# A change to a kernel

A Trainium2 kernel in Tile for eight cores. Each change is traced through the code before it is run; then its result is given, and at the end why.

## The inputs

From the reference program:

~~~python
D_MODEL = 1024
BATCH = 1
SEQ = 1024
DEPTH = 1
CHUNK = 64
Q_BLOCK = 128
SB_HEADS = 8
SB_HEAD_DIM = 64
SB_WIDTH = SB_HEADS * SB_HEAD_DIM
DA_HEADS = 4
DA_HEAD_DIM = 64
DA_V_DIM = 2 * DA_HEAD_DIM
DA_QK_WIDTH = DA_HEADS * 2 * DA_HEAD_DIM
DA_V_WIDTH = DA_HEADS * DA_V_DIM
D_FF = 2816
N_SUB = 3
EPS = 1e-6
NEG = -1e30
IN_SIZES = (SB_WIDTH, SB_WIDTH, SB_WIDTH, DA_QK_WIDTH, DA_QK_WIDTH, DA_V_WIDTH, D_MODEL, D_MODEL)
IN_WIDTH = sum(IN_SIZES)
IN_SPLITS = tuple(int(v) for v in np.cumsum(IN_SIZES)[:-1])
kernel_name = "hybrid_stickbreak_diffattn_macaron_block"
_drawn_inputs = setup_float32
def setup_float32(seed: int = 0) -> dict:
    key = jax.random.key(0)
    ks = jax.random.split(key, 24)
    f32 = jnp.float32
    def dense(k, shape, fan_in):
        return jax.random.normal(k, shape, f32) * fan_in ** -0.5
    L, D, F = DEPTH, D_MODEL, D_FF
    return {
        "x": jax.random.normal(ks[0], (BATCH, SEQ, D), f32),
        "c": jax.random.normal(ks[1], (BATCH, D), f32),
        "w_ada": dense(ks[2], (L, D, N_SUB * 3 * D), D),
        "b_ada": 0.01 * jax.random.normal(ks[3], (L, N_SUB * 3 * D), f32),
        "norm_pre": 1.0 + 0.05 * jax.random.normal(ks[4], (L, N_SUB, D), f32),
        "norm_post": 1.0 + 0.05 * jax.random.normal(ks[5], (L, N_SUB, D), f32),
        "ffn1_w_gate": dense(ks[6], (L, D, F), D),
        "ffn1_w_up": dense(ks[7], (L, D, F), D),
        "ffn1_w_down": dense(ks[8], (L, F, D), F),
        "w_in": dense(ks[9], (L, D, IN_WIDTH), D),
        "da_lambda_q1": 0.1 * jax.random.normal(ks[10], (L, DA_HEAD_DIM), f32),
        "da_lambda_k1": 0.1 * jax.random.normal(ks[11], (L, DA_HEAD_DIM), f32),
        "da_lambda_q2": 0.1 * jax.random.normal(ks[12], (L, DA_HEAD_DIM), f32),
        "da_lambda_k2": 0.1 * jax.random.normal(ks[13], (L, DA_HEAD_DIM), f32),
        "da_subln": 1.0 + 0.05 * jax.random.normal(ks[14], (L, DA_V_DIM), f32),
        "w_branch_sb": dense(ks[15], (L, SB_WIDTH, D), SB_WIDTH),
        "w_branch_da": dense(ks[16], (L, DA_V_WIDTH, D), DA_V_WIDTH),
        "w_out": dense(ks[17], (L, D, D), D),
        "ffn2_w_gate": dense(ks[18], (L, D, F), D),
        "ffn2_w_up": dense(ks[19], (L, D, F), D),
        "ffn2_w_down": dense(ks[20], (L, F, D), F),
    }
def setup_float32(seed=0):
    import zlib
    import numpy as np
    out = dict(_drawn_inputs(seed))
    spreads = {}
    factors = {'b_ada': 3.752,
     'da_lambda_q1': 198.08,
     'da_subln': 3.326,
     'da_lambda_q2': 40.2,
     'da_lambda_k2': 8.0}
    for name, (base, spread) in spreads.items():
        noise = np.random.default_rng([zlib.crc32(name.encode()), seed]).standard_normal(out[name].shape)
        drawn = base * np.exp(spread * noise) if base else spread * noise
        out[name] = __import__('jax').numpy.asarray(drawn.astype(out[name].dtype))
    for name, factor in factors.items():
        out[name] = (out[name] * factor).astype(out[name].dtype)
    return out
def setup_inputs():
    return {k: jnp.asarray(v).astype(jnp.bfloat16) for k, v in setup_float32(0).items()}
~~~

## The kernel

This version passes the check below.

~~~python
from contextlib import ExitStack
from concourse import mybir
import concourse.bass as bass
from concourse.masks import make_identity
bf = mybir.dt.bfloat16
f32 = mybir.dt.float32
i32 = mybir.dt.int32
A = mybir.AluOpType
AF = mybir.ActivationFunctionType
AX = mybir.AxisListType
EIGHT = ("core_a", "core_b", "hbm")
EPS = 1e-6
CH = [(0, 512), (512, 256), (768, 256)]
MT = [(0, 128), (128, 128), (256, 96)]
NC = len(CH)
TL = [t // 8 for _, t in CH]
TO = [t // 8 for t, _ in CH]
PARTS = [[(0, t)] for t in TL]
MM = 0.27
def input_shard_spec():
    return {
        "c": (None, EIGHT),
        "w_ada": (None, EIGHT, None),
        "ffn1_w_gate": (None, None, EIGHT),
        "ffn1_w_up": (None, None, EIGHT),
        "ffn1_w_down": (None, EIGHT, None),
        "ffn2_w_gate": (None, None, EIGHT),
        "ffn2_w_up": (None, None, EIGHT),
        "ffn2_w_down": (None, EIGHT, None),
    }
class Weaver:
    def __init__(self):
        self.now = 0.0
        self.tasks = []
        self.events = {}
    def spawn(self, prio, gen, at=0.0):
        self.tasks.append([at, prio, len(self.tasks), gen, None])
    def fire(self, name, delay=0.0):
        self.events[name] = self.now + delay
    def run(self):
        while self.tasks:
            for t in self.tasks:
                if t[4] is not None and t[4] in self.events:
                    t[0] = max(t[0], self.events[t[4]])
                    t[4] = None
            free = [t for t in self.tasks if t[4] is None]
            assert free, [t[4] for t in self.tasks]
            first = min(t[0] for t in free)
            self.now = max(self.now, first)
            t = min((t for t in free if t[0] <= self.now), key=lambda t: (t[1], t[2]))
            try:
                y = next(t[3])
            except StopIteration:
                self.tasks.remove(t)
                continue
            if isinstance(y, str):
                t[4] = y
            else:
                self.now += y[0]
                t[0] = self.now + y[1]
def kernel(tc, ins, outs):
    nc = tc.nc
    fin = [[nc.dram_tensor(f"fin{c}_{h}", [8 * tn, 1024], bf) for h, (_, tn) in enumerate(PARTS[c])] for c in range(NC)]
    wv_ = Weaver()
    fire = wv_.fire
    E = mybir.EngineType
    es = ExitStack()
    with es:
        es.enter_context(tc.manual_schedule(engines={E.PE, E.Activation, E.DVE, E.Pool, E.SP}))
        keep = es.enter_context(tc.sbuf_pool(name="keep", bufs=1))
        tmp = es.enter_context(tc.sbuf_pool(name="tmp", bufs=1))
        ps_mm = es.enter_context(tc.psum_pool(name="ps_mm", bufs=2))
        ps_sc = es.enter_context(tc.psum_pool(name="ps_sc", bufs=2))
        ps_ex = es.enter_context(tc.psum_pool(name="ps_ex", bufs=1))
        ps_sm = es.enter_context(tc.psum_pool(name="ps_sm", bufs=1))
        def sm_tile(shape, dt=f32):
            return ps_sm.tile(list(shape), dt, name="smt", tag="sm")
        def mm_tile(shape=(128, 512), dt=f32):
            return ps_mm.tile(list(shape), dt, name="mmt", tag="mm")
        def ex_tile(shape=(128, 512), dt=f32):
            return ps_ex.tile(list(shape), dt, name="ext", tag="ex")
        def sc_tile(shape=(128, 1024), dt=f32):
            return ps_sc.tile(list(shape), dt, name="sct", tag="sc")
        W = [keep.tile([128, 8, CH[c][1]], bf, name=f"W{c}") for c in range(NC)]
        Z = [keep.tile([128, 8, CH[c][1]], bf, name=f"Z{c}") for c in range(NC)]
        Y = [keep.tile([128, 8, 2 * TL[c]], bf, name=f"Y{c}") for c in range(NC)]
        YS = [keep.tile([128, 8, 2 * TL[c]], bf, name=f"YS{c}") for c in range(NC)]
        U1s = [keep.tile([128, 8, TL[c]], bf, name=f"U1s{c}") for c in range(NC)]
        U2s = [keep.tile([128, 8, TL[c]], bf, name=f"U2s{c}") for c in range(NC)]
        hT = [keep.tile([128, 8, TL[c]], f32, name=f"hT{c}") for c in range(NC)]
        md0s = keep.tile([128, 16], f32, name="md0s")
        md0 = keep.tile([128, 8, 16], f32, name="md0")
        md1s = keep.tile([128, 56], f32, name="md1s")
        md1 = keep.tile([128, 8, 56], f32, name="md1")
        cc = es.enter_context(
            tc.collective(
                replica_groups=[list(range(8))],
                shared_outs=[t[:] for t in (*W, *Z, *Y, md0, md1)] + [f[:, :] for g in fin for f in g],
                sems=2 + 4 * NC + 2 * sum(len(p) for p in PARTS),
            )
        )
        sems = list(cc.sems)
        def send(dst, src, **kw):
            s = sems.pop()
            inc = cc.remote_dma_broadcast_einops(dst, src, remote_sem=s, **kw)
            cc.wait_inc(s, inc, acquire=[dst])
        last = {}
        def mm(*a, **k):
            last["pe"] = nc.tensor.matmul(*a, **k)
            return last["pe"]
        def load(out, in_, gate=None):
            d = nc.sync.dma_start(out=out, in_=in_)
            if gate is not None:
                tc.add_manual_dep(
                    d.ins,
                    gate.ins.name,
                    mybir.DependencyInfo(mybir.DependencyClass.Sync, mybir.DependencyReason.DATA),
                    reason="bulk load behind the exchanges",
                )
        p1 = tc.sbuf_pool(name="p1", bufs=1)
        p1p = p1.__enter__()
        wada0 = p1p.tile([128, 2048], bf, name="wada0")
        wada1 = p1p.tile([128, 7168], bf, name="wada1")
        rows = p1p.tile([128, 128], bf, name="rows")
        half = keep.tile([128, 1], f32, name="half")
        nc.vector.memset(half[:], 0.5)
        nc.vector.memset(rows[96:128, :], 0.0)
        nc.sync.dma_start(out=rows[120:121, :], in_=ins["c"][0:1, :])
        nc.sync.dma_start(out=rows[0:72, :], in_=ins["b_ada"][0].rearrange("(a p) -> a p", p=128))
        nc.sync.dma_start(out=wada0[:], in_=ins["w_ada"][0, :, 0:2048])
        nc.sync.dma_start(out=rows[72:96, :], in_=ins["norm_pre"][0].rearrange("v (a p) -> (v a) p", p=128))
        nc.sync.dma_start(out=rows[96:120, :], in_=ins["norm_post"][0].rearrange("v (a p) -> (v a) p", p=128))
        xt = [p1p.tile([128, 2, 1024], bf, name=f"xt{i}") for i in range(4)]
        xs = [xt[i // 2][:, i % 2, :] for i in range(8)]
        def load_x(i):
            load(xt[i][:], ins["x"][0, 256 * i : 256 * i + 256, :].rearrange("(a p) f -> p a f", p=128))
        load_x(0)
        load_x(1)
        def ffn_tiles(n):
            wg = keep.tile([128, 8, 352], bf, name=f"wg{n}", tag="wg")
            wu = keep.tile([128, 8, 352], bf, name=f"wu{n}", tag="wu")
            wd = keep.tile([128, 3, 1024], bf, name=f"wd{n}", tag="wd")
            return wg, wu, wd
        def load_ffn(n, w, i, gate=None):
            if i < 2:
                v = ins[f"ffn{n}_w_{'gate' if i == 0 else 'up'}"][0].rearrange("(k p) f -> p k f", p=128)
                load(w[i][:], v, gate)
            else:
                d = ins[f"ffn{n}_w_down"][0]
                load(w[2][:, 0:2, :], d[0:256, :].rearrange("(k p) f -> p k f", p=128), gate)
                load(w[2][0:96, 2, :], d[256:352, :], gate)
        w1 = ffn_tiles(1)
        load_ffn(1, w1, 0)
        pid = nc.sync.partition_id()
        o64 = pid * 64
        o128 = (pid // 2) * 128
        warm = keep.tile([128, 1], f32, name="warm")
        nc.scalar.activation(warm[:], half[:], AF.Tanh)
        ident = keep.tile([128, 128], bf, name="ident")
        make_identity(nc, ident[:])
        def rsqrt(out, x, n):
            t = tmp.tile([128, n], f32, name="rs_t", tag="rs_s" if n <= 64 else "rs_l", bufs=2 if n <= 64 else 1)
            nc.vector.tensor_scalar(out.bitcast(i32), x.bitcast(i32), -0.5, 1597463007.0, A.mult, A.add)
            for _ in range(2):
                yield 0.0, 0.5
                nc.vector.tensor_tensor(t[:], out, out, A.mult)
                nc.vector.scalar_tensor_tensor(t[:], t[:], -0.5, x, A.mult, A.mult)
                nc.vector.scalar_tensor_tensor(out, t[:], 1.5, out, A.add, A.mult)
        prow = mm_tile((128, 128), bf)
        nc.tensor.transpose(prow[:], rows[:], ident[:])
        cols = keep.tile([128, 128], f32, name="cols")
        nc.vector.tensor_copy(cols[:], prow[:])
        cs = keep.tile([128, 1], f32, name="cs")
        csb = keep.tile([128, 1], bf, name="csb")
        nc.scalar.activation(cs[:], cols[:, 120:121], AF.Tanh, scale=0.5)
        nc.vector.scalar_tensor_tensor(cs[:], cs[:], 1.0, cols[:, 120:121], A.add, A.mult)
        nc.vector.tensor_scalar(csb[:], cs[:], 0.5, None, A.mult)
        pm = ex_tile((128, 16))
        for j in range(16):
            mm(pm[:, j : j + 1], wada0[:, 128 * j : 128 * j + 128], csb[:], start=True, stop=True)
        g0 = nc.vector.tensor_copy(md0s[:], pm[:])
        send(md0[:], md0s[:], repeat="R p v -> S p R v")
        load_ffn(1, w1, 1, g0)
        load_x(2)
        load_x(3)
        load_ffn(1, w1, 2)
        def warm_pe(n):
            p = sm_tile((128, 512))
            for _ in range(n):
                nc.tensor.matmul(p[:], ident[:], wada0[:, 0:512], start=True, stop=True)
        xsq = [p1p.tile([128, 1024], bf, name=f"xsq{j}") for j in range(2)]
        rsx = []
        pt_turn = [0]
        def pt_tile():
            pt_turn[0] += 1
            if pt_turn[0] % 2:
                return mm_tile((128, 512), bf)
            return sc_tile((128, 512), bf)
        def x_squares(h):
            tiles = [CH[h][0] // 128 + i for i in range(CH[h][1] // 128)]
            ms = keep.tile([128, 4], f32, name=f"ms{h}")
            rs = keep.tile([128, 4], f32, name=f"rs{h}")
            n = len(tiles)
            for i in range(n):
                x_ = xs[tiles[i]]
                if h or i % 2 == 0:
                    nc.scalar.activation(xsq[0][:], x_, AF.Square, scale=1.0 / 32, accum_out=ms[:, i : i + 1])
                else:
                    nc.vector.tensor_tensor_reduce(xsq[1][:], x_, x_, 1.0 / 1024, 0.0, A.mult, A.add, ms[:, i : i + 1])
            if h:
                yield 0.0, 2.5
            nc.vector.tensor_scalar(ms[:, 0:n], ms[:, 0:n], EPS, None, A.add)
            yield from rsqrt(rs[:, 0:n], ms[:, 0:n], n)
            yield 0.0, 0.5
            for i in range(n):
                x_ = xs[tiles[i]]
                if i == 2:
                    nc.scalar.activation(x_, x_, AF.Copy, scale=rs[:, i : i + 1])
                else:
                    nc.vector.tensor_scalar(x_, x_, rs[:, i : i + 1], None, A.mult)
        def x_transposes(h, f):
            t0, T = CH[h]
            pt = pt_tile()
            for i in range(T // 128):
                nc.tensor.transpose(
                    pt[:, 128 * i : 128 * i + 128], xs[t0 // 128 + i][:, 128 * f : 128 * f + 128], ident[:]
                )
            if f % 2:
                nc.scalar.activation(
                    W[h][:, f, :], pt[:, 0:T], AF.Identity, scale=a0[:, f : f + 1], bias=s0[:, f : f + 1]
                )
            else:
                nc.vector.tensor_scalar(W[h][:, f, :], pt[:, 0:T], a0[:, f : f + 1], s0[:, f : f + 1], A.mult, A.add)
        warm_pe(10)
        for _ in x_squares(0):
            pass
        red0 = keep.tile([128, 16], f32, name="red0")
        nc.vector.tensor_reduce(red0[:], md0[:].rearrange("p r v -> p v r"), AX.X, A.add)
        a0 = keep.tile([128, 8], f32, name="a0")
        s0 = keep.tile([128, 8], f32, name="s0")
        nc.vector.tensor_tensor(s0[:], red0[:, 0:8], cols[:, 0:8], A.add)
        nc.vector.tensor_tensor(a0[:], red0[:, 8:16], cols[:, 8:16], A.add)
        nc.vector.scalar_tensor_tensor(a0[:], a0[:], 1.0, cols[:, 72:80], A.add, A.mult)
        for f in range(8):
            x_transposes(0, f)
        onesD = keep.tile([128, 128], bf, name="onesD")
        onesV = keep.tile([128, 128], bf, name="onesV")
        negm = keep.tile([128, 128], bf, name="negm")
        tab = keep.tile([128, 8, 4], f32, name="tab")
        sel = keep.tile([128, 4], f32, name="sel")
        B = keep.tile([128, 1024], f32, name="B")
        lqk = keep.tile([128, 4, 64], bf, name="lqk")
        subln = keep.tile([128, 1], bf, name="subln")
        coef = keep.tile([128, 1], f32, name="coef")
        sub = keep.tile([128, 1], f32, name="sub")
        def prep():
            for c in range(1, NC):
                yield from x_squares(c)
                yield 0.0, 2.5
                for f in range(8):
                    x_transposes(c, f)
                    if f % 2:
                        yield 0.3, 1.2
                fire(f"W{c}")
        xo = p1p.tile([128, 1024], bf, name="xo")
        wq = keep.tile([128, 8, 128], bf, name="wq")
        wk = keep.tile([128, 8, 128], bf, name="wk")
        wv = keep.tile([128, 8, 192], bf, name="wv")
        wga = keep.tile([128, 8, 1024], bf, name="wga", tag="wga")
        wgd = keep.tile([128, 8, 1024], bf, name="wgd")
        win = ins["w_in"][0].rearrange("(k p) n -> p k n", p=128)
        D = {}
        def loads():
            yield 0.0, 1.0
            for c in range(NC):
                load(
                    xo[TO[c] : TO[c] + TL[c], :],
                    ins["x"][0, bass.ds(pid * TL[c] + CH[c][0], TL[c]), :],
                    last["pe"],
                )
            fire("xo", 4.0)
            for h in range(4):
                load(wada1[:, 1792 * h : 1792 * h + 1792], ins["w_ada"][0, :, 2048 + 1792 * h : 3840 + 1792 * h], last["pe"])
                yield 0.0, 1.6
            fire("wada1", 2.5)
            for dst, off in (
                (wk[:, :, 0:64], o64 + 512),
                (wk[:, :, 64:128], o64 + 2048),
                (wq[:, :, 0:64], o64),
                (wq[:, :, 64:128], o64 + 1536),
                (wv[:, :, 0:64], o64 + 1024),
            ):
                load(dst, win[:, :, bass.ds(off, 64)], last["pe"])
                yield 0.0, 1.8
            load(wv[:, :, 64:192], win[:, :, bass.ds(o128 + 2560, 128)], last["pe"])
            yield 0.0, 1.8
            for t, off in ((wga, 3072), (wgd, 4096)):
                for k in range(0, 8, 2):
                    load(t[:, k : k + 2, :], win[:, k : k + 2, off : off + 1024], last["pe"])
                    yield 0.0, 1.9
            yield "p2"
            for n, w in (("w_branch_sb", D["wsb"]), ("w_branch_da", D["wda"])):
                for k in range(0, 4, 2):
                    load(w[:, k : k + 2], ins[n][0].rearrange("(k p) f -> p k f", p=128)[:, k : k + 2], last["pe"])
                    yield 0.0, 1.9
            yield f"ffn1{NC - 1}"
            D["w2"] = ffn_tiles(2)
            for i in range(3):
                load_ffn(2, D["w2"], i, last["pe"])
                yield 0.0, 2.5
            fire("w2", 2.0)
            yield "gA1"
            D["wo"] = keep.tile([128, 8, 1024], bf, name="wo", tag="wga")
            for k in range(0, 8, 2):
                load(
                    D["wo"][:, k : k + 2],
                    ins["w_out"][0].rearrange("(k p) f -> p k f", p=128)[:, k : k + 2],
                    last["pe"],
                )
            fire("wo", 4.0)
        def consts():
            nc.vector.memset(onesD[:], 1.0 / 1024)
            nc.vector.memset(onesV[:], 1.0 / 128)
            for j, n in enumerate(("da_lambda_q1", "da_lambda_k1", "da_lambda_q2", "da_lambda_k2")):
                nc.gpsimd.dma_start(out=lqk[:, j, :], in_=ins[n][0:1, :].to_broadcast([128, 64]))
            nc.gpsimd.dma_start(out=subln[:], in_=ins["da_subln"][0].rearrange("(p o) -> p o", o=1))
            yield 0.0, 0.0
            nc.gpsimd.memset(negm[:], 0.0)
            nc.gpsimd.affine_select(
                out=negm[:], in_=negm[:], compare_op=A.is_gt, fill=-1e30, base=0, pattern=[[1, 128]], channel_multiplier=-1
            )
            for r in range(8):
                nc.gpsimd.memset(tab[:, r, 0:1], -8.0 * 2.0 ** (-2.0 * (r // 2 + 1)))
                nc.gpsimd.memset(tab[:, r, 1:2], float(r % 2))
                nc.gpsimd.memset(tab[:, r, 2:3], float(1 - r % 2))
            nc.gpsimd.memset(tab[:, :, 3:4], 0.0)
            nc.gpsimd.iota(B[:].bitcast(i32), pattern=[[1, 1024]], base=-896, channel_multiplier=-1)
            yield 0.0, 6.0
            vpid = nc.vector.partition_id()
            nc.vector.tensor_copy(sel[:], tab[:, bass.ds(vpid, 1), :].rearrange("p o f -> p (o f)"))
            nc.scalar.activation(B[:], B[:].bitcast(i32), AF.Abs)
            yield 0.0, 1.5
            nc.vector.tensor_scalar(B[:], B[:], sel[:, 0:1], None, A.mult)
            nc.vector.memset(B[0:64, 960:1024], -8e30)
            lt = keep.tile([128, 64], f32, name="lt")
            ls = keep.tile([128, 2], f32, name="ls")
            for j in range(2):
                nc.vector.tensor_tensor_reduce(
                    lt[:], lqk[:, 2 * j, :], lqk[:, 2 * j + 1, :], 1.0, 0.0, A.mult, A.add, ls[:, j : j + 1]
                )
            yield 0.0, 1.0
            le = keep.tile([128, 2], f32, name="le")
            nc.scalar.activation(le[:], ls[:], AF.Exp)
            lam = keep.tile([128, 1], f32, name="lam")
            nc.vector.tensor_tensor(lam[:], le[:, 0:1], le[:, 1:2], A.subtract)
            nc.vector.tensor_scalar(lam[:], lam[:], 0.2, sel[:, 1:2], A.add, A.mult)
            nc.vector.tensor_tensor(coef[:], sel[:, 2:3], lam[:], A.subtract)
            nc.vector.tensor_scalar(sub[:], subln[:], 0.8, None, A.mult)
            fire("consts", 0.5)
        def own():
            yield "xo"
            px = ex_tile((128, 8, 128), bf)
            for f in range(8):
                nc.tensor.transpose(px[:, f, :], xo[:, 128 * f : 128 * f + 128], ident[:])
            for c in range(NC):
                nc.vector.tensor_copy(hT[c][:], px[:, :, TO[c] : TO[c] + TL[c]])
            yield 0.7, 0.0
        G, av, sv = [], [a0], [s0[:]]
        def modul():
            yield "xo"
            yield "wada1"
            pm1 = ex_tile((128, 56))
            for j in range(56):
                mm(pm1[:, j : j + 1], wada1[:, 128 * j : 128 * j + 128], csb[:], start=True, stop=True)
            nc.vector.tensor_copy(md1s[:], pm1[:])
            send(md1[:], md1s[:], repeat="R p v -> S p R v")
            yield 3.0, 4.0
            mdb = keep.tile([128, 56], f32, name="mdb")
            nc.vector.tensor_reduce(mdb[:], md1[:].rearrange("p r v -> p v r"), AX.X, A.add)
            nc.vector.tensor_tensor(mdb[:], mdb[:], cols[:, 16:72], A.add)
            def vec(v):
                return mdb[:, 8 * (v - 2) : 8 * (v - 2) + 8]
            for i in range(3):
                g = keep.tile([128, 8], f32, name=f"G{i}")
                nc.vector.scalar_tensor_tensor(
                    g[:], vec(3 * i + 2), 0.5, cols[:, 96 + 8 * i : 104 + 8 * i], A.mult, A.mult
                )
                G.append(g)
            for i in (1, 2):
                a = keep.tile([128, 8], f32, name=f"a{i}")
                nc.vector.scalar_tensor_tensor(
                    a[:], vec(3 * i + 1), 1.0, cols[:, 72 + 8 * i : 80 + 8 * i], A.add, A.mult
                )
                av.append(a)
                sv.append(vec(3 * i))
            fire("mod", 2.0)
        def swap():
            yield f"W{NC - 1}"
            yield "mod"
            p1.__exit__(None, None, None)
            p2 = es.enter_context(tc.sbuf_pool(name="p2", bufs=1, reuse_waits="tile"))
            D["p2"] = p2
            D["wsb"] = p2.tile([128, 4, 1024], bf, name="wsb")
            D["wda"] = p2.tile([128, 4, 1024], bf, name="wda")
            D["QT"] = p2.tile([128, 1024], bf, name="QT")
            D["KT"] = p2.tile([128, 1024], bf, name="KT")
            D["V"] = p2.tile([128, 8, 256], bf, name="V")
            fire("p2")
        def bc8(v, n):
            return v.rearrange("p (f o) -> p f o", o=1).to_broadcast([128, 8, n])
        def bct(v, n, m=8):
            return v.rearrange("p (o t) -> p o t", o=1).to_broadcast([128, m, n])
        def ffn(n, c, rhs, need, dst):
            for e in need:
                yield e
            wg, wu, wd = w1 if n == 1 else D["w2"]
            T = CH[c][1]
            parts = PARTS[c] if n == 2 else [(0, TL[c])]
            cost = T / 512 * MM
            hs = []
            for m0, m in MT:
                pg = mm_tile()
                for k in range(8):
                    mm(pg[0:m, 0:T], wg[:, k, m0 : m0 + m], rhs(k), start=k == 0, stop=k == 7)
                    if k == 3 and T > 256:
                        yield 4 * cost, 0.0
                th = tmp.tile([128, T], f32, name="th", bufs=2)
                nc.scalar.activation(th[0:m], pg[0:m, 0:T], AF.Tanh, scale=0.5)
                nc.vector.scalar_tensor_tensor(th[0:m], th[0:m], 1.0, pg[0:m, 0:T], A.add, A.mult)
                yield (4 if T > 256 else 8) * cost, 0.0
                pu = sc_tile((128, 512)) if n == 1 or c else mm_tile()
                for k in range(8):
                    mm(pu[0:m, 0:T], wu[:, k, m0 : m0 + m], rhs(k), start=k == 0, stop=k == 7)
                    if k == 3 and T > 256:
                        yield 4 * cost, 0.0
                hh = tmp.tile([128, T], bf, name="hh", bufs=3)
                nc.vector.scalar_tensor_tensor(hh[0:m], th[0:m], 0.5, pu[0:m, 0:T], A.mult, A.mult)
                hs.append(hh)
                yield (4 if T > 256 else 8) * cost, 0.0
            tn = parts[0][1]
            nb = 512 // (8 * tn)
            S = keep.tile([128, len(parts), 8, 8, tn], bf, name="S", tag="S")
            for h, (lo, _) in enumerate(parts):
                for f0 in range(0, 8, nb):
                    odd = (f0 // nb) % 2
                    pd = (mm_tile if odd or (n == 2 and c == 0) else sc_tile)((128, nb, 8, tn))
                    for b in range(nb):
                        f = f0 + b
                        for k, (m0, m) in enumerate(MT):
                            mm(
                                pd[:, b],
                                wd[0:m, k, 128 * f : 128 * f + 128],
                                hs[k][0:m].rearrange("p (s t) -> p s t", s=8)[:, :, lo : lo + tn],
                                start=k == 0,
                                stop=k == 2,
                            )
                    o = S[:, h, :, f0 : f0 + nb, :]
                    src = pd[:].rearrange("p b s t -> p s b t")
                    if odd or n == 1:
                        nc.scalar.copy(o, src)
                    else:
                        nc.vector.tensor_copy(o, src)
                    yield 3 * MM * nb * tn / 64, 0.0
                d = dst[:] if len(parts) == 1 else dst[:, :, 8 * lo : 8 * lo + 8 * tn]
                send(d, S[:, h].rearrange("p s f t -> p s (f t)"), rearrange="R p S n -> S p R n")
                fire(f"F{n}{c}{h}", 1.2 + 2.9 * tn / 64)
            fire(f"ffn{n}{c}")
        def psum_sum(R, n):
            p = ex_tile()
            for r in range(8):
                mm(p[:, 0:n], ident[:], R[:, r], start=r == 0, stop=r == 7)
            return p
        def meansq_mm(sq, tl):
            pss = sm_tile((128, tl))
            for f in range(8):
                mm(pss[:], onesD[:], sq[:, f, :], start=f == 0, stop=f == 7)
            ms = tmp.tile([128, tl], f32, name="msq", tag="msq", bufs=2)
            nc.vector.tensor_scalar(ms[:], pss[:], EPS, None, A.add)
            rs = tmp.tile([128, tl], f32, name="rsq", tag="rsq", bufs=2)
            yield 0.2, 0.4
            yield from rsqrt(rs[:], ms[:], tl)
            yield 0.0, 0.5
            return rs
        def square(src, scale, tl):
            sq = tmp.tile([128, 8, tl], bf, name="sq", tag="sq", bufs=3)
            nc.scalar.activation(sq[:].rearrange("p f t -> p (f t)"), src, AF.Square, scale=scale)
            return sq
        def post(p, i, h, scale, tl, out, cost):
            n = 8 * tl
            yg = tmp.tile([128, 8, tl], f32, name="yg", tag="yg", bufs=2)
            sq = square(p[:, 0:n], scale, tl)
            nc.vector.tensor_tensor(
                yg[:], p[:, 0:n].rearrange("p (f t) -> p f t", f=8), bc8(G[i][:], tl), A.mult
            )
            yield cost, 1.0
            rs = yield from meansq_mm(sq, tl)
            nc.vector.tensor_tensor(yg[:], yg[:], bct(rs[:], tl), A.mult)
            nc.vector.tensor_tensor(out, h, yg[:], A.add)
            yield 0.0, 1.2
        def pre(i, c, dst):
            tl = TL[c]
            sq = square(hT[c][:].rearrange("p f t -> p (f t)"), 1.0, tl)
            ua = tmp.tile([128, 8, tl], f32, name="ua", tag="ua", bufs=2)
            nc.gpsimd.tensor_tensor(ua[:], hT[c][:], bc8(av[i][:], tl), A.mult)
            yield 0.0, 0.9
            rs = yield from meansq_mm(sq, tl)
            nc.vector.tensor_tensor(ua[:], ua[:], bct(rs[:], tl), A.mult)
            nc.vector.tensor_tensor(dst[:], ua[:], bc8(sv[i], tl), A.add)
            yield 0.0, 0.9
        def rhs0(c):
            return lambda k: W[c][:, k, :]
        def rhsg(t, c):
            v = t[:].rearrange("p r (f t) -> p r f t", f=8)
            return lambda k: v[:, :, k, :]
        def exchange1(c):
            yield f"F1{c}0"
            yield "mod"
            p = psum_sum(Z[c], 8 * TL[c])
            yield from post(p, 0, hT[c][:], 1.0, TL[c], hT[c][:], 8 * MM * TL[c] / 64)
            yield from pre(1, c, U1s[c])
            send(W[c][:], U1s[c][:].rearrange("p f t -> p (f t)"), repeat="R p n -> S p R n")
            fire(f"U1s{c}")
            fire(f"U1{c}", 1.2 + 2.9 * TL[c] / 64)
        TG = [[keep.tile([128, 8 * TL[c]], f32, name=f"tg{c}{b}") for b in range(2)] for c in range(NC)]
        def gates(c):
            yield f"U1s{c}"
            for br, w in enumerate((wga, wgd)):
                pg = mm_tile()
                tl = TL[c]
                for f in range(8):
                    for k in range(8):
                        mm(
                            pg[:, f * tl : (f + 1) * tl],
                            w[:, k, 128 * f : 128 * f + 128],
                            U1s[c][:, k, :],
                            start=k == 0,
                            stop=k == 7,
                        )
                nc.scalar.activation(TG[c][br][:], pg[:, 0 : 8 * tl], AF.Tanh, scale=0.5)
                if br == 0:
                    fire(f"gA{c}", 0.0)
                yield 2.4 * tl / 64, 0.0
            fire(f"g{c}")
        def attention(c):
            t0, T = CH[c]
            nr = 128 // TL[c]
            nq = T // 128
            yield f"U1{c}"
            yield "p2"
            yield "consts"
            if c:
                yield f"attn{c - 1}"
            p2, QT, KT, V = D["p2"], D["QT"], D["KT"], D["V"]
            u = rhsg(W[c], c)
            Wv = W[c][:].rearrange("p r (f t) -> p f r t", f=8)
            def u_copy(i):
                uc = p2.tile([128, 8, nr, TL[c]], bf, name="uc", tag="row", bufs=4)
                nc.vector.tensor_copy(uc[:], Wv[:, :, nr * i : nr * i + nr, :])
                return uc
            ucs = [u_copy(0)]
            for w, dst, eng in ((wk, KT, 0), (wq, QT, 1)):
                p = mm_tile()
                for k in range(8):
                    mm(p[:, 0:T], w[:, k, :], u(k), start=k == 0, stop=k == 7)
                if eng:
                    nc.scalar.copy(dst[:, t0 : t0 + T], p[:, 0:T])
                else:
                    nc.vector.tensor_copy(dst[:, t0 : t0 + T], p[:, 0:T])
                yield 8 * MM * T / 512, 0.0
            def v_proj(i):
                uc = ucs.pop()
                if i + 1 < nq:
                    ucs.append(u_copy(i + 1))
                p = mm_tile((128, 192))
                for k in range(8):
                    mm(p[:], uc[:, k].rearrange("p r t -> p (r t)"), wv[:, k, :], start=k == 0, stop=k == 7)
                kt = t0 // 128 + i
                nc.vector.tensor_scalar(V[:, kt, 0:64], p[:, 0:64], sel[:, 2:3], None, A.mult)
                nc.vector.tensor_scalar(V[:, kt, 64:128], p[:, 0:64], sel[:, 1:2], None, A.mult)
                nc.scalar.copy(V[:, kt, 128:256], p[:, 64:192])
            def scores(i):
                qt = t0 // 128 + i
                N = 128 * (qt + 1)
                qs = slice(128 * qt, 128 * qt + 128)
                pz = sc_tile()
                for n0 in range(0, N, 512):
                    n1 = min(N, n0 + 512)
                    end = n1 == N
                    mm(pz[:, n0:n1], QT[0:64, qs], KT[0:64, n0:n1], start=True, stop=not end, skip_group_check=True)
                    if end:
                        mm(pz[:, N - 128 : N], negm[:], ident[:], start=False, stop=True, skip_group_check=True)
                t = p2.tile([128, 1025], f32, name="t", bufs=2)
                nc.scalar.activation(t[:, 0:N], pz[:, 0:N], AF.Tanh, scale=0.0625)
                nc.gpsimd.tensor_scalar(t[:, 0:N], t[:, 0:N], -1.0, 1.0, A.mult, A.add)
                pd = sc_tile()
                for n0 in range(0, N, 512):
                    n1 = min(N, n0 + 512)
                    mm(pd[:, n0:n1], QT[64:128, qs], KT[64:128, n0:n1], start=True, stop=True)
                mx = tmp.tile([128, 1], f32, name="mx", bufs=3)
                nc.vector.tensor_tensor_reduce(
                    pd[:, 0:N], pd[:, 0:N], B[:, 1024 - N : 1024], 0.125, -3e38, A.add, A.max, mx[:]
                )
                nc.vector.tensor_scalar(mx[:], mx[:], -1.0, None, A.mult)
                pe = p2.tile([128, 1024], bf, name="pe", tag="row", bufs=4)
                sm = tmp.tile([128, 1], f32, name="sm", bufs=3)
                nc.scalar.activation(pe[:, 0:N], pd[:, 0:N], AF.Exp, bias=mx[:], accum_out=sm[:])
                nc.gpsimd.memset(t[:, N : N + 1], 1.0)
                rev = t[:, N - 1 :: -1]
                nc.vector.tensor_tensor_scan(rev, rev, half[:].to_broadcast([128, N]), 1.0, A.mult, A.mult)
                w = p2.tile([128, 1024], bf, name="w", tag="row", bufs=4)
                nc.gpsimd.tensor_tensor(w[:, 0:N], t[:, 1 : N + 1], t[:, 0:N], A.subtract)
                nc.vector.reciprocal(sm[:], sm[:])
                nc.vector.tensor_scalar(pe[:, 0:N], pe[:, 0:N], sm[:], coef[:], A.mult, A.mult)
                return w, pe
            def turn(i, src, a):
                nb = t0 // 128 + i + 1
                ptp = mm_tile((128, 8, 128), bf)
                for b in range(nb):
                    nc.tensor.transpose(ptp[:, b, :], src[:, 128 * b : 128 * b + 128], ident[:])
                wT = p2.tile([128, 8, 128], bf, name=f"wT{a}", bufs=1)
                nc.scalar.copy(wT[:, 0:nb, :], ptp[:, 0:nb, :])
                return wT
            def values(i, wTs):
                nb = t0 // 128 + i + 1
                po = sm_tile((128, 2, nr, TL[c]))
                for a, wT in wTs:
                    for b in range(nb):
                        mm(po[:, a], V[:, b, 128 * a : 128 * a + 128], wT[:, b, :], start=b == 0, stop=b == nb - 1)
                nc.vector.tensor_copy(
                    YS[c][:, nr * i : nr * i + nr, :].rearrange("p s (a t) -> p s a t", a=2),
                    po[:].rearrange("p a s t -> p s a t"),
                )
            def size(i):
                return (t0 // 128 + i + 1) / 8.0
            cur = scores(0)
            yield 1.2 * size(0), 0.0
            for i in range(nq):
                v_proj(i)
                yield 0.9, 0.0
            for i in range(nq):
                nxt = None
                if i + 1 < nq:
                    nxt = scores(i + 1)
                    yield 1.2 * size(i + 1), 2.0 * size(i) + 0.5
                else:
                    yield 0.0, 3.0
                wTs = []
                for a in (1, 0):
                    wTs.append((a, turn(i, cur[a], a)))
                    yield 0.65 * size(i) + 0.1, 0.0
                yield 0.0, 0.8
                values(i, wTs)
                yield 1.3 * size(i), 0.3
                cur = nxt
            send(Y[c][:], YS[c][:], rearrange="R p S n -> S p R n")
            fire(f"attn{c}")
            fire(f"Y{c}", 2.5)
        def mix(c):
            tl = TL[c]
            n = 8 * tl
            if c:
                yield f"mix{c - 1}"
            yield f"Y{c}"
            Yv = Y[c][:].rearrange("p (a b) n -> p a b n", b=2)
            ya = tmp.tile([128, 4, tl], bf, name="ya")
            yd = tmp.tile([128, 4, tl], f32, name="yd")
            nc.vector.tensor_tensor(yd[:], Yv[:, :, 0, tl:], Yv[:, :, 1, tl:], A.add)
            sq = tmp.tile([128, 4, tl], bf, name="sqd")
            nc.scalar.activation(sq[:], yd[:], AF.Square)
            nc.vector.tensor_tensor(ya[:], Yv[:, :, 0, 0:tl], Yv[:, :, 1, 0:tl], A.add)
            yield 0.0, 1.0
            pss = ex_tile()
            mm(pss[:, 0 : 4 * tl], onesV[:], sq[:].rearrange("p a t -> p (a t)"), start=True, stop=True)
            ms = tmp.tile([128, 4 * tl], f32, name="msd")
            nc.vector.tensor_scalar(ms[:], pss[:, 0 : 4 * tl], EPS, None, A.add)
            rs = tmp.tile([128, 4 * tl], f32, name="rsd")
            yield 0.1, 0.4
            yield from rsqrt(rs[:], ms[:], 4 * tl)
            yield 0.0, 0.5
            ydn = tmp.tile([128, 4, tl], bf, name="ydn")
            nc.vector.scalar_tensor_tensor(
                ydn[:], yd[:], sub[:], rs[:].rearrange("p (a t) -> p a t", a=4), A.mult, A.mult
            )
            yield f"g{c}"
            mg = tmp.tile([128, n], f32, name="mg")
            mgb = tmp.tile([128, 8, tl], bf, name="mgb")
            for br, (w, y) in enumerate(((D["wsb"], ya), (D["wda"], ydn))):
                tg = TG[c][br]
                pb = mm_tile()
                for f in range(8):
                    for k in range(4):
                        mm(
                            pb[:, f * tl : (f + 1) * tl],
                            w[:, k, 128 * f : 128 * f + 128],
                            y[:, k, :],
                            start=k == 0,
                            stop=k == 3,
                        )
                if br == 0:
                    nc.vector.scalar_tensor_tensor(mg[:], tg[:], 1.0, pb[:, 0:n], A.add, A.mult)
                    yield 1.2 * tl / 64, 1.0
                else:
                    nc.vector.scalar_tensor_tensor(tg[:], tg[:], 1.0, pb[:, 0:n], A.add, A.mult)
                    nc.vector.tensor_tensor(mgb[:].rearrange("p f t -> p (f t)"), mg[:], tg[:], A.add)
                    yield 1.2 * tl / 64, 1.5
            yield "wo"
            pz = ex_tile()
            for f in range(8):
                for k in range(8):
                    mm(
                        pz[:, f * tl : (f + 1) * tl],
                        D["wo"][:, k, 128 * f : 128 * f + 128],
                        mgb[:, k, :],
                        start=k == 0,
                        stop=k == 7,
                    )
            fire(f"mix{c}")
            yield from post(pz, 1, hT[c][:], 0.5, tl, hT[c][:], 2.4 * tl / 64)
            yield from pre(2, c, U2s[c])
            send(Z[c][:], U2s[c][:].rearrange("p f t -> p (f t)"), repeat="R p n -> S p R n")
            fire(f"U2{c}", 1.2 + 2.9 * TL[c] / 64)
        fins = [(c, h) for c in range(NC) for h in range(len(PARTS[c]))]
        def final(c, h):
            lo, tn = PARTS[c][h]
            n = 8 * tn
            yield f"F2{c}{h}"
            if c or h:
                yield f"fin{fins.index((c, h)) - 1}"
            src = W[c][:] if len(PARTS[c]) == 1 else W[c][:, :, 8 * lo : 8 * lo + n]
            p = psum_sum(src, n)
            hb = tmp.tile([128, 8, tn], bf, name="hb", tag="hb")
            yield from post(p, 2, hT[c][:, :, lo : lo + tn], 1.0, tn, hb[:], 8 * MM * tn / 64)
            pt = ex_tile((tn, 1024), bf)
            for f in range(8):
                nc.tensor.transpose(pt[:, 128 * f : 128 * f + 128], hb[:, f, :], ident[:])
            FS = tmp.tile([tn, 1024], bf, name="FS", tag="FS")
            nc.vector.tensor_copy(FS[:], pt[:])
            send(fin[c][h][:, :], FS[:], repeat="R t f -> S (R t) f")
            t0, T = CH[c]
            o = outs[0][0, t0 : t0 + T, :].rearrange("(r t) f -> r t f", r=8)[:, lo : lo + tn, :]
            nc.sync.dma_start(out=o, in_=fin[c][h][:, :].rearrange("(r t) f -> r t f", r=8))
            fire(f"fin{fins.index((c, h))}")
            yield 0.6, 0.0
        sp = wv_.spawn
        sp(0, loads())
        sp(1, prep(), 4.0)
        sp(1, consts(), 1.0)
        sp(1, own())
        sp(1, modul())
        sp(0, swap())
        sp(2, ffn(1, 0, rhs0(0), [], Z[0]))
        for c in range(1, NC):
            sp(2, ffn(1, c, rhs0(c), [f"W{c}", f"ffn1{c - 1}"], Z[c]))
        for c in range(NC):
            sp(1, exchange1(c))
            sp(3, attention(c))
            sp(4, gates(c))
            sp(4, mix(c))
        for c in range(NC):
            sp(6, ffn(2, c, rhsg(Z[c], c), [f"ffn2{c - 1}" if c else f"ffn1{NC - 1}", "w2", f"U2{c}"], W[c]))
        for c in range(NC):
            for h in range(len(PARTS[c])):
                sp(5, final(c, h))
        wv_.run()
~~~

## The check

Each version is built for the chip and then run in the instruction-level simulator with its race detector on. The run must end, and the outputs must be finite and agree with the reference within bounds. A version can fail by a data race, a semaphore race, a deadlock, NaN or inf, wrong values, a read of memory that it has not written, or a refusal by the build. The simulator fills memory that was never written with NaN and refuses most reads of bytes that still belong to an earlier tile. Tile gives a tile its slot at its first write; tiles of one tag take their slots in the order in which the code first writes them, while other ready work may be reordered; a deadlock over slots is found when the kernel is built. The race detector takes semaphore waits and drains, with what follows from them, as order. Queue order serves between TensorE's matmuls and transposes, except in the row-tile case below; on another engine it does not order a compute instruction's write after an earlier compute instruction's read, whatever the distance. It also counts as data races, when nothing orders them, two engines on one PSUM bank and 32-partition quadrant, reads included; two matmuls from different row tiles of one tiling mode into one bank and quadrant; and two Pool instructions in which different Q7 cores both read or both write the same 16 partitions, the cores being counted from each operand's start partition. A wait on an engine's compute instruction covers its earlier compute instructions. Most reads of SBUF or PSUM bytes last written under another tensor's name are refused, padding included.

## Change 1, to the kernel above

~~~diff
--- before.py
+++ after.py
@@ -10,7 +10,7 @@
 AX = mybir.AxisListType
 EIGHT = ("core_a", "core_b", "hbm")
 EPS = 1e-6
-CH = [(0, 512), (512, 256), (768, 256)]
+CH = [(0, 256), (256, 256), (512, 256), (768, 256)]
 MT = [(0, 128), (128, 128), (256, 96)]
 NC = len(CH)
 TL = [t // 8 for _, t in CH]
~~~

### Trace

1. One hunk: `CH` becomes four chunks of 256. So `NC`=4, `TL`=[32]*4, `TO`=[0,32,64,96], `PARTS` four one-entry lists. Touched: per-chunk tiles `W/Z/Y/YS/U1s/U2s/hT/TG`, four `fin` tensors, semaphores, weave events `W3`, `ffn13`, and the emission order of everything the Weaver interleaves.

2. Semaphores: `2 + 4*NC + 2*4` = 26. Sends: md0, md1, then per chunk ffn1, U1, Y, U2, ffn2 and fin, 6×4+2 = 26. The list is exactly drained.

3. Shapes: `loads` fills `xo` rows 0..127 in four 32-row loads. `ffn` has nb = 512/256 = 2, so each `pd` is 512 fp32, one bank. `nr`=4, `nq`=2 in attention; the last N is 1024. `x_squares(0)` has n=2, and its `i == 2` branch simply never runs. Per-chunk SBUF totals are proportional to T, whose sum stays 1024.

4. Could `rs_s` (bufs=2) be held by three rsqrt generators? Around time 24 to 27, `prep` and `exchange1(0)` hold one each; the other exchanges have not begun. No third holder there.

5. Emission order is the real question: `gates(c)` waits only on `U1s{c}`, while `wga`/`wgd` are loaded by `loads` without an event. Is `U1s0` now earlier than the last `wgd` load? The weave clock has to be run. ffn1 steps cost 8×0.135 = 1.08 and down steps 0.81.

6. ffn1(0): six steps plus `own` 0.7 plus four down steps end at 11.50. `wada1` fires at 11.57; `modul` costs 3.0 and delays 4.0, resumes at 18.57, so `mod` is 20.57. `prep` reaches its last pair at 19.07 and fires `W1` at 20.57. ffn1(1) cannot start earlier; in the old kernel ffn1(0) alone filled about 20 units of PE time.

7. `loads`: the six small projection loads come out at 9.07, 11.50, 14.57, 16.37, 18.17, 19.97. `wga` pairs come out at 22.73 (its t is 21.77, but ffn is running), 25.09, 27.25, 29.95. `wgd` k=0 follows at 32.07, with next time 33.97.

8. Correction to step 7: the first `wga` pair is at 22.73 and its next time is 24.63, which gives the 25.09 stated; the rest stands.

9. `exchange1(0)` starts at 20.57: psum to 21.65, meansq at 22.73, rsqrt resumptions at 24.01, 25.09, 26.17, result at 27.25, `pre` at 29.14, second meansq at 30.25, rsqrt at 31.26, 32.37, 32.87, multiply at 33.37. It sends and fires `U1s0` at 34.27.

10. ffn1(1) ends at 32.37. ffn1(2) needs `W2`. `prep` for chunk 2: pairs at 29.95, 32.07, 33.57, 35.47, so `W2` fires at 36.97. Attention waits for `p2`, which needs `W3`. So from 34.27 no prio-2 or prio-3 task is free and `gates(0)` runs.

11. `gates(0)` br=0 at 34.27 reads `wga`, complete since 29.95; it costs 2.4×32/64 = 1.2, to 35.47. `wgd` k=2 came out at 33.97, next time 35.87. At 35.47 `prep` runs to 35.77, then `exchange1(1)` (F110 at 35.02) to 36.85. There `loads` emits `wgd` k=4, next 38.75. Then `gates(0)` br=1 is chosen, before `W2` at 36.97.

12. That step emits `w[:, k, 128 * f : ...]` with `w` = `wgd` for k = 0..7. The `wgd[:, 6:8, :]` load is emitted only at 38.75 or later. Does anything write these bytes earlier? `wgd` is a fresh `keep` tile with its own tag, and its only writer is that loop. Tile derives a read-after-write edge only from an earlier write in code order, so the matmul waits for no such load. It reads unwritten SBUF.

13. Would small clock errors close it? With br=1 moved earlier in the gap, even more of `wgd` is missing. Only `W2` firing before br=1 would hide it; the margin is 0.12, thin but computed from the printed costs.

14. Remaining: `wo` reuses `wga`'s slot after `gA1`, while gates 2 and 3 still read `wga`; `mix(0)` reaches `wo` after attention 0, `Y0` and several delays, leaving gaps for the later gates. No certain fault there.

15. Forecast: the reordered weave makes `gates(0)` read `wgd` k=6,7 before its load is issued. This is fixed at emission, not by schedule, so a read of never-written memory should be met first.

Verdict before the run: it reads memory that it has not written, or goes out of bounds (chance of passing: 14 in 100).

### Result

The version read memory that it had not written, or went out of bounds.

~~~text
concourse.bass_interp.WorkerFailure: Worker process crashed during simulation: 1 (exit code 1), 2 (exit code 1), 3 (exit code 1), 4 (exit code 1), 6 (exit code 1), 7 (exit code 1), 8 (exit code 1)
Worker 1 raised RuntimeError: Attempt to read data for sbuf tensor wgd_298 (id: 77) accessed memory that's uninitialized
(The other workers' errors are in this exception's `raised`, and on stderr.)
~~~

## Trying a fix

Steps 11 and 12 found this fault. `wgd_298` is the tile `wgd`; on the traced clock `gates(0)` emits its second branch before `loads` emits `wgd[:, 6:8, :]`. A repair must supply an event per gate weight. The fixed `gA1` before `wo` takes the slot of `wga` is tied to chunk 1, while gates 2 and 3 still read `wga`.

~~~diff
--- before.py
+++ after.py
@@ -295,8 +295,9 @@
             load(wv[:, :, 64:192], win[:, :, bass.ds(o128 + 2560, 128)], last["pe"])
             yield 0.0, 1.8
-            for t, off in ((wga, 3072), (wgd, 4096)):
+            for n, t, off in (("wga", wga, 3072), ("wgd", wgd, 4096)):
                 for k in range(0, 8, 2):
                     load(t[:, k : k + 2, :], win[:, k : k + 2, off : off + 1024], last["pe"])
                     yield 0.0, 1.9
+                fire(n)
             yield "p2"
             for n, w in (("w_branch_sb", D["wsb"]), ("w_branch_da", D["wda"])):
@@ -310,5 +311,5 @@
                 yield 0.0, 2.5
             fire("w2", 2.0)
-            yield "gA1"
+            yield f"gA{NC - 1}"
             D["wo"] = keep.tile([128, 8, 1024], bf, name="wo", tag="wga")
             for k in range(0, 8, 2):
@@ -526,4 +527,5 @@
             yield f"U1s{c}"
             for br, w in enumerate((wga, wgd)):
+                yield ("wga", "wgd")[br]
                 pg = mm_tile()
                 tl = TL[c]
~~~

Each gate branch is now emitted after all four loads of its weight, so the matmuls get their read-after-write edges. No event cycle arises: `loads` needs no gate before it fires them, and `gates(3)` needs no `wo`. The wait stands before `mm_tile`, so no PSUM slot is held over it. The new risk is the shifted weave: three holders of `msq`, `rsq` or `rs_s`, with two slots each, would deadlock. The exchanges look spaced widely enough. Chance of passing: 66 in 100.

The patched version passed the check.

The run confirms that the build, the values and the slots hold with both events and the later `wo` in place; no hunk was tested alone, and the patched version was not run on a chip. The patch cures the fault. "A repair must supply an event per gate weight" is false: one event fired after both load loops would do. The `gA` hunk emits the `wo` load after the last chunk's `gA`. `attention` (`wq`, `wk`, `wv`) and `mix` (`wsb`, `wda`) still lack load events.

## Why change 1 failed

The deciding rule comes from the language and the code: Tile orders a read only behind writes already traced. In the kernel before the change `ffn1(0)` alone costs 19.44 and `F100` comes 4.1 later, so `exchange1(0)` cannot start before 23.54. That protection was only pace (full clock not recounted).

A chip would be harmed: the Trainium skill's DMA page lets only a completion semaphore show landed data, and none is waited for. The gates would take whatever those bytes held before the load, which itself waits on `last["pe"]`, a matmul no earlier than the gates' own (not run).

The trace in hindsight. Steps 11 and 12 decided it, by the real cause. False numbers: step 6, "end at 11.50", is 10.42 (6.48+0.7+3.24), and "11.57" for `wada1` is 11.30. Step 7, "9.07, 11.50", is 8.80 and 10.60. From there the clock values of steps 6 to 12 run 0.27 late: `mod` 20.30 for "20.57", `U1s0` 34.00 for "34.27", last load 38.48 for "38.75". The shift is uniform there, so order and the 0.12 margin stand. Step 8 corrects nothing. Step 14's doubt on `wo` is settled by the first run: that version was built with `gA1` in place, and a deadlock over slots is found when the kernel is built; the patched version waits for the last chunk's `gA` before it loads `wo`. No step rested on left-out lines.

To carry over. When chunk sizes change in a kernel whose emission order follows a cost clock, check every consumer of a loaded tile for an event fired after that load; an order held only by elapsed cost can flip and leave the read with no write to wait for.
